# A change to a kernel

A Trainium2 kernel in raw Bass. Each change is traced through the code before it is run; then its result is given, and at the end why.

## The inputs

From the reference program:

~~~python
D_MODEL = 2048
BATCH = 1
SEQ = 256
DEPTH = 1
GMLP_WIDTH = 1024
GMLP_GROUPS = 8
GMLP_GROUP_DIM = GMLP_WIDTH // GMLP_GROUPS
CHUNK = 128
ATTN_HEADS = 8
HEAD_DIM = 128
ATTN_WIDTH = ATTN_HEADS * HEAD_DIM
Q_LORA_RANK = 512
IDX_HEADS = 16
IDX_HEAD_DIM = 64
IDX_ROPE_DIM = 32
INDEX_TOPK = 256
QUERY_BLOCK = 128
ROPE_THETA = 10000.0
FFN_HIDDEN = -(-8 * D_MODEL // (3 * 256)) * 256
N_MOD = 6
NORM_EPS = 1e-6
COL_UV = 0
COL_QLAT = COL_UV + 2 * GMLP_WIDTH
COL_K = COL_QLAT + Q_LORA_RANK
COL_V = COL_K + ATTN_WIDTH
COL_KIDX = COL_V + ATTN_WIDTH
COL_IDXW = COL_KIDX + IDX_HEAD_DIM
COL_GATE = COL_IDXW + IDX_HEADS
IN_COLS = COL_GATE + 2 * D_MODEL
DEPTH_2 = 2
N_A_LAYERS = DEPTH_2 // 2
N_B_LAYERS = DEPTH_2 - N_A_LAYERS
RMS_EPS = 1e-6
E_A = D_MODEL
POOL_WINDOWS = (2, 4, 8, 16)
N_POOL_GROUPS = len(POOL_WINDOWS)
POOL_GROUP_DIM = E_A // N_POOL_GROUPS
HEADS_PER_GROUP = D_MODEL // HEAD_DIM
DILATED_PAIRS = ((128, 1), (512, 4), (2048, 16))
NEG_INF = -1e30
def setup_inputs(seed=0):
    out = dict(first_inputs(seed))
    for name, value in second_inputs(seed + 1).items():
        if name != "x":
            out[name + "_2"] = value
    return out
def setup_inputs(seed=0):
    import zlib
    import numpy as np
    out = dict(_drawn_inputs(seed))
    spreads = {}
    factors = {'gmlp_ln_b': 8.0, 'kidx_ln_b': 5.438, 'norm_kv_2': 3.58, 'norm_b_2': 3.432}
    for name, (base, spread) in spreads.items():
        noise = np.random.default_rng([zlib.crc32(name.encode()), seed]).standard_normal(out[name].shape)
        drawn = base * np.exp(spread * noise) if base else spread * noise
        out[name] = __import__('jax').numpy.asarray(drawn.astype(out[name].dtype))
    for name, factor in factors.items():
        out[name] = (out[name] * factor).astype(out[name].dtype)
    return out
~~~

## The kernel

This version passes the check below. Parts that the changes do not touch are left out, as marked.

~~~python
from contextlib import ExitStack, contextmanager
import numpy as np
import concourse.bass as bass
from concourse import mybir
F32 = mybir.dt.float32
F32R = mybir.dt.float32r
BF16 = mybir.dt.bfloat16
ALU = mybir.AluOpType
ACT = mybir.ActivationFunctionType
AX_X = mybir.AxisListType.X
P = 128
TT = 2
T = TT * P
D = 2048
KD = D // P
N = 512
UNIT = 1024
RING = 4
# ... lines 19 to 23 left out
FFN = 5632
FT = FFN // N
FK = FFN // P
# ... lines 27 to 53 left out
HALF_TILES = KD // 2
# ... lines 55 to 63 left out
MERGE0, OUT0, FFN0 = GATES0 + 64, GATES0 + 96, GATES0 + 128
# ... lines 65 to 69 left out
FFN_MOD = 5
def spaced(first, units, n):
    return [first + i * units // n for i in range(n)]
LATE = spaced(GATES0 + 20, 44, 44) + spaced(MERGE0, 32, 30) + spaced(OUT0, 24, 22) + spaced(FFN0 + 8, 64, 32)
# ... lines 74 to 83 left out
assert LATE[RING_LATE - 1] < FFN0 <= LATE[RING_LATE]
MODS = {unit: 1 for unit in LATE[RING_LATE:]}
LATE_SUMS = [LATE[b * KD + KD - 1] + 3 * half for b in range(LATE_WIDE) for half in range(2)]
TAKES = [unit + 5 for unit in LATE_SUMS]
RING_MODS = START_UNITS + RING_LATE
# ... lines 89 to 91 left out
TILES_BEFORE_MERGE = TILES_BEFORE_GATES + 8
TILES_BEFORE_OUT = TILES_BEFORE_MERGE + 8
TILES_BEFORE_DOWN = TILES_BEFORE_OUT + 4 + 2 * FT
# ... lines 95 to 108 left out
class Counts:
    def __init__(self):
        self.n, self.turn, self.steps = {}, None, {}
    def at(self, name, div=1):
# ... lines 113 to 118 left out
    def up(self, name, k=1, div=1):
        self.n[name] = self.n.get(name, 0) + k
        return self.at(name, div)
# ... lines 122 to 125 left out
    def loop(self, engine, turns, **steps):
        first = dict(self.n)
        self.steps = steps
        with engine.Fori(0, turns) as turn:
            self.turn = turn
            yield turn
        self.turn, self.steps = None, {}
        done = {k: v - first.get(k, 0) for k, v in self.n.items() if v != first.get(k, 0)}
        assert done == steps, (done, steps)
        for k, s in steps.items():
            self.n[k] = first.get(k, 0) + turns * s
def two_blocks(nc, x_in, fm_in, row_in, table_in, mask1_in, mask2_in, pool_in, ws_in, kidx_in,
               wa, wb, wc, out):
    with ExitStack() as ctx:
        def sem(name):
            return ctx.enter_context(nc.semaphore(name))
# ... lines 142 to 148 left out
        raw = sb("raw", [P, RING, UNIT])
        hi = sb("hi", [P, RING, UNIT], F32R)
# ... lines 151 to 154 left out
        tok = sb("tok", [P, 2, TT, N])
# ... lines 156 to 179 left out
        sgt = sb("sgt", [P, TT, N])
        h_at = top[0]
        Hh = sb("Hh", [P, KD, T], F32R)
        Hl = sb("Hl", [P, KD, T], F32R)
# ... lines 184 to 217 left out
        top[0] = q_at + 12 * KB
        selb = sb("selb", [P, 384])
        kx = sb("kx", [P, TT, 80])
        mask1 = sb("mask1", [P, P])
        macc = sb("macc", [P, 2, UNIT])
        score = sb("score", [P, 384])
        wsT = sb("wsT", [P, 8, P])
# ... lines 225 to 230 stand in the diff
            (q_at, q_at + 4 * KB, free + 24 * KB, free + 28 * KB, free, free + 4 * KB))]
        late_raw = [sb(f"late_raw{i}", [P, UNIT], at=at) for i, at in enumerate(
            (q_at, q_at + 4 * KB, x_at, x_at + 8 * KB))]
        hidh = sb("hidh", [P, FK, T], F32R, at=free)
        hidl = sb("hidl", [P, FK, T], F32R, at=free + FK * T * 4)
        macc_end = sb("macc_end", [P, UNIT], at=free + 2 * FK * T * 4)
        fmix = sb("fmix", [P, TT, D], at=h_at)
# ... lines 238 to 248 left out
        sums = [u[:].rearrange("p a (b t) -> p (a b) t", b=2), tok[:, 0].rearrange("p a (b t) -> p (a b) t", b=2)]
# ... lines 250 to 260 left out
        assert max(end1, top[0], free + 2 * FK * T * 4 + UNIT * 4) <= nc.sbuf_usable_end, (
            end1, top[0], free + 2 * FK * T * 4 + UNIT * 4, nc.sbuf_usable_end)
# ... lines 263 to 280 left out
        memory_set = sem("memory_set")
        ws_ready = sem("ws_ready")
        unit_split = sem("unit_split")
        hi_ready = sem("hi_ready")
        unit_used = sem("unit_used")
        acc_free = [sem(f"acc_free{i}") for i in range(4)]
        tb_free = [sem(f"tb_free{i}") for i in range(4)]
        tok_ready = sem("tok_ready")
# ... lines 289 to 294 stand in the diff
        uv_summed = sem("uv_summed")
        z_ready = sem("z_ready")
        in_split = sem("in_split")
        in_hi = sem("in_hi")
        in_scaled = sem("in_scaled")
        var_ready = sem("var_ready")
        std_ready = sem("std_ready")
# ... lines 302 to 343 left out
        def cols(start, n):
            return bass.ds(start, n) if not isinstance(start, int) else slice(start, start + n)
        def vec(name, k, n=1):
            return fm[:, cols(k + FM[name], n)]
        def late_sums(block):
            if block >= LATE_WIDE - 2:
                return (macc_end, macc_tok)[block % 2][:]
            return macc[:, block % 2, :]
        def part_at(part, tt):
            if part < 2:
                return k_part[:, part, tt, :]
# ... lines 355 to 360 stand in the diff
            sp.dma_start(fm[:], fm_in).then_inc(fm_loaded, 16)
            c = Counts()
            def load(src):
                s = c.slot("unit", RING)
                unit = c.n.get("unit", 0)
                if RING <= unit < RING + FIRST_UNITS:
                    sp.wait_ge(unit_used, unit + 1)
                elif unit >= RING:
                    sp.wait_ge(unit_split, c.at("unit") - (RING - 1))
                sp.dma_start(raw[:, s, 0:src.shape[-1]], src).then_inc(raw_loaded[s], 16)
# ... lines 371 to 387 left out
            def stream(w, first, units):
                turns = (units - first) // RING
                with c.loop(sp, turns, unit=RING) as turn:
                    for j in range(RING):
                        load(w[bass.ds(turn * RING + (first + j), 1)].rearrange("a p n -> (a p) n"))
                for i in range(first + turns * RING, units):
# ... lines 394 to 403 left out
            for unit in range(FIRST_UNITS, FFN0):
# ... lines 405 to 409 left out
            stream(wa, RING_MODS + FFN0, STREAM)
# ... lines 411 to 418 left out
        def _(pool):
# ... lines 420 to 425 left out
            for tt in range(TT):
                ins = pool.tensor_scalar(kn[:, tt, :], kx[:, tt, 0:IDIM], mv[:, tt, 0:1], rstd[:, tt:tt + 1],
                                         ALU.subtract, ALU.mult)
# ... lines 429 to 436 left out
            pool.wait_ge(kn_step, 3)
            pool.tensor_tensor(kr[:, :, 0:ih], kn[:, :, ih:IROPE], iropeS[:, :, 0:ih], ALU.mult)
            pool.tensor_tensor(kr[:, :, ih:IROPE], kn[:, :, 0:ih], iropeS[:, :, ih:IROPE], ALU.mult)
            pool.tensor_copy(kd[:, :, IROPE:IDIM], kn[:, :, IROPE:IDIM])
            pool.tensor_tensor(kd[:, :, 0:IROPE], kn[:, :, 0:IROPE], iropeC[:], ALU.mult).then_inc(kn_step, 1)
            pool.wait_ge(kn_step, 4)
            pool.tensor_tensor(kd[:, :, 0:IROPE], kd[:, :, 0:IROPE], kr[:], ALU.add).then_inc(kn_step, 1)
# ... lines 444 to 449 stand in the diff
            def split(units, n_wide=UNIT):
                for _ in range(units):
                    n = 4 * 80 if c.n.get("unit", 0) in NARROW else n_wide
                    c.up("raw", MODS.get(c.n.get("unit", 0), 0))
                    r, s = c.slot("raw", RING), c.slot("unit", RING)
                    act.wait_ge(raw_loaded[r], c.at("raw", RING) * 16 + 16)
                    c.up("raw")
                    act.wait_ge(unit_used, c.at("unit") + 1)
                    act.activation(hi[:, s, 0:n], raw[:, r, 0:n], ACT.Copy).then_inc(hi_ready, 1)
                    c.up("unit")
            def split_to(unit, n=UNIT):
                split(unit - c.n.get("unit", 0), n)
            def tile_done(ahead=RING):
                act.wait_ge(unit_used, c.at("unit") + (RING - ahead))
# ... lines 464 to 466 left out
            def take_hi(dst, k, b, gain=None, last=True):
                if gain is None:
                    ins = act.activation(dst[:, cols(k, 2), :], tb[:, b, :].rearrange("p (k t) -> p k t", k=2), ACT.Copy)
                else:
                    for j in range(2):
                        ins = act.activation(dst[:, cols(k + j, 1), :], tb[:, b:b + 1, j * T:(j + 1) * T], ACT.Copy,
# ... lines 473 to 475 left out
            def take_hi_tile(dst, k, gain=None):
                for b in range(2):
                    act.wait_ge(tr_split, c.up("split"))
                    take_hi(dst, k + 2 * b, b, gain and (lambda j, b=b: gain(2 * b + j)))
            def copy_tile(dst, k):
                for b in range(2):
                    act.wait_ge(tr_copy, c.up("copy"))
                    act.activation(dst[:, cols(k + 2 * b, 2), :], tb[:, b, :].rearrange("p (k t) -> p k t", k=2),
                                   ACT.Copy).then_inc(tb_free[b], 1)
            def read_out(dst_of, pair, func=ACT.Copy, scaled=False):
                for tt in range(TT):
                    ins = act.activation(dst_of(tt), acc[:, 2 * pair + tt, :], func,
                                         scale=rstd[:, tt:tt + 1] if scaled else 1.0)
                    ins.then_inc(acc_free[2 * pair + tt], 1)
            def square_tile(pair, col):
                tile_done(3)
                for tt in range(TT):
                    act.activation(junk[:, tt, :], acc[:, 2 * pair + tt, :], ACT.Square,
                                   accum_out=ssqp[:, tt, cols(col, 1)]).then_inc(evac, 1)
# ... lines 495 to 501 left out
            def chunk(i):
                return slice(i * N, (i + 1) * N)
            def store_gate(i):
                act.wait_ge(row_ready, c.up("row"))
                act.activation(gate_row[:], tb[0:KD, 2, 0:P], ACT.Copy).then_inc(row_copied, 1)
# ... lines 507 to 512 left out
            def square_x():
                for i in range(2):
                    n = slice(i * D // 2, (i + 1) * D // 2)
# ... lines 516 to 521 left out
            def put_by(part):
                finished(4 if part == 0 else 2 + 2 * part + 1)
                for tt in range(TT):
                    b = 2 * (part % 2) + tt
                    act.activation(part_at(part, tt), acc[:, b, :], ACT.Copy).then_inc(acc_free[b], 1)
# ... lines 527 to 529 left out
            def scale_first():
# ... lines 531 to 534 left out
                act.activation(Hh[:, 0:2, :], xnT[:, 0:2, :], ACT.Copy).then_inc(in_hi, 1)
# ... lines 536 to 540 left out
            def scale_in(q):
# ... lines 542 to 546 left out
                act.activation(Hh[:, 4 * q:4 * q + 4, :], xnT[:, 4 * q:4 * q + 4, :], ACT.Copy).then_inc(in_hi, 1)
# ... lines 548 to 556 left out
            for n in (slice(0, D // 2), slice(D // 2, D)):
                for tt in range(TT):
                    act.activation(xn[:, tt, n], x[:, tt, n], ACT.Copy, scale=rstd[:, tt:tt + 1]).then_inc(start_normed, 1)
            for k in range(KD // 2):
                act.wait_ge(tr_copy, c.up("copy"))
                act.activation(xnT[:, 2 * k:2 * k + 2, :], tb[:, k % 3, :].rearrange("p (k t) -> p k t", k=2), ACT.Copy)\
# ... lines 563 to 567 left out
            c.up("raw", FIRST_UNITS)
# ... lines 569 to 599 left out
            act.activation(kxT[0:80, :], tb[0:80, 2, 0:T], ACT.Copy).then_inc(tb_free[2], 1)
            split_to(K3B)
            act.wait_ge(tr_copy, c.up("copy"))
            act.activation(kx[:], tb[:, 2, 0:TT * 80].rearrange("p (t n) -> p t n", t=TT), ACT.Copy).then_inc(tb_free[2], 1)
            split_to(K3B + 1)
            take_hi_tile(qlath, 0, lambda j: vec("qlat_g", j))
# ... lines 606 to 620 left out
            act.activation(kT2[0:64, 0, :], tb[0:64, 2, 0:T], ACT.Copy)
            act.activation(kT2[64:128, 1, :], tb[64:128, 2, 0:T], ACT.Copy).then_inc(tb_free[2], 1)
# ... lines 623 to 644 left out
            for upto in range(GATES0 + 10, MERGE0 + 6):
# ... lines 646 to 649 left out
                if since_exp == 0 and 0 <= exp_of < HEADS1:
                    for tt, at in ((0, slice(T, T + P)), (1, slice(0, T))):
# ... lines 652 to 655 left out
                if since_turn == 0 and 0 <= turn_of < HEADS1:
                    act.wait_ge(tr_copy, c.up("copy"))
                    act.activation(pt1[:], tb[:, 1, 0:384], ACT.Copy).then_inc(tb_free[1], 1)
                if 0 <= upto - TURN0 - 4 < 6:
                    act.wait_ge(tr_split, c.up("split"))
                    take_hi(Hh, 2 * (upto - TURN0 - 4), (upto - TURN0) % 2)
                if upto >= MERGE0 + 4:
                    act.wait_ge(tr_split, c.up("split"))
                    take_hi(Hh, 12 + 2 * (upto - MERGE0 - 4), upto % 2)
                if since == 0 and n >= 0:
                    finished(GATES0 + 8 * n + 7)
                    read_out(lambda tt: sg[:, tt, n * N:(n + 1) * N], n % 2, ACT.Sigmoid)
            for j in range(4):
# ... lines 669 to 672 left out
                take_hi_tile(mergedh, j * 4)
# ... lines 674 to 683 left out
            split_to(FFN0)
# ... lines 685 to 699 left out
            finished(FFN0 - 1)
# ... lines 701 to 709 left out
            def take_scaled(k):
                act.wait_ge(tr_split, c.up("split"))
# ... lines 712 to 714 left out
            def scale_x(i):
                for tt in range(TT):
                    ins = act.activation(mix[:, tt, chunk(i)], x[:, tt, chunk(i)], ACT.Copy, scale=rstd2[:, tt:tt + 1])
                ins.then_inc(xs_ready, 1)
            assert c.n["split"] == TURNED_BEFORE_FFN
            act.wait_ge(tr_split, c.up("split"))
            scaled_hi(0, 0, 0).then_inc(first_hi, 1)
            act.wait_ge(tr_split, c.up("split"))
# ... lines 723 to 725 left out
                take_scaled(k)
            act.wait_ge(half_rstd, c.up("rstd", 2 * TT))
            scale_x(2)
            split(1)
            take_scaled(3)
            split(1)
            scale_x(3)
# ... lines 733 to 752 stand in the diff
                if t == 0:
                    load_root()
                split(1)
            split(FK // 2 - RING)
            base = c.up("base")
            for tt in range(TT):
                if tt == 0:
                    act.wait_ge(half_done, c.up("half"))
                else:
                    tile_done(1)
# ... lines 763 to 767 left out
            def take_pair(k):
                act.wait_ge(tr_split, c.up("split"))
                take_hi(Hh, 2 * k, (k + 1) % 4, lambda j: vec("norm_a", 2 * k + j))
            def square_half(i, tt):
                n = slice(i * D // 2, (i + 1) * D // 2)
# ... lines 773 to 777 left out
            for kt in range(2):
                act.wait_ge(tr_split, c.up("split"))
                act.activation(Hh[:, kt, :], tb[:, kt, 0:T], ACT.Copy, scale=vec("norm_a", kt)).then_inc(first_normed, 1)
# ... lines 781 to 793 left out
            def pooled_group(g, first=8):
                split(first)
                tile_done()
                act.wait_ge(pool_split, g)
                read_out(lambda tt: u[:, tt, :], 0, scaled=True)
                for b in range(2):
                    act.wait_ge(u_turned, c.up("u_turned"))
                    act.activation(uT[:, 2 * b:2 * b + 2, :], tb[:, 2 + b, :].rearrange("p (k t) -> p k t", k=2), ACT.Copy)\
# ... lines 802 to 804 left out
                tile_done()
                read_out(lambda tt: sgt[:, tt, :], 1, ACT.Silu, scaled=True)
                split(4)
                take_hi_tile(zh, g * 4, lambda j: vec("scale_a", g * 4 + j))
            pooled_group(0, 8 + 4 - 9)
            with c.loop(act, 3, unit=20, raw=20, split=2, u_turned=2) as g:
                pooled_group(g + 1)
            c.n["acc0"] = c.n["acc1"] = TILES_BEFORE_OUT_A // 2
            split(1)
            with c.loop(act, 2, unit=16, raw=16, split=4, acc0=1, acc1=1) as i:
                for e in range(2):
                    split(7)
                    n = c.up(f"acc{e}")
                    for tt in range(TT):
                        act.wait_ge(acc_free[2 * e + tt], n + 1)
                        act.activation(x[:, tt, cols((i * 2 + e) * N, N)], tok[:, e, tt, :], ACT.Copy)
                        ins = act.activation(junk[:, tt, :], tok[:, e, tt, :], ACT.Square, accum_out=ssqp[:, tt, cols(i * 2 + e, 1)])
                    ins.then_inc(evac, 1)
                    for b in range(2):
                        act.wait_ge(tr_split, c.up("split"))
# ... lines 825 to 832 left out
            with c.loop(act, 4, unit=16, raw=16, copy=2) as i:
# ... lines 834 to 836 left out
                tile_done()
                read_out(lambda tt: v2[:, tt, cols(i * N, N)], 1, scaled=True)
                split(2)
            def take_queries(n):
                b, g = divmod(n, NG)
                split_to(QUERIES_AT[n] + 5)
                for bank in range(2):
                    act.wait_ge(tr_copy, c.up("copy"))
                    k = 2 * bank * NG + g
                    act.activation(qT2[b % 2][:, k:k + NG + 1:NG, :], tb[:, bank, :].rearrange("p (k t) -> p k t", k=2), ACT.Copy)\
                        .then_inc(tb_free[bank], 1)
            def exponents(head):
                split_to(SCORES_AT[head] + 5)
                for tt, at in ((1, slice(0, NG * T)), (0, slice(NG * T, NG * (T + P)))):
# ... lines 851 to 854 left out
            def take_keys(head):
                split_to(SCORES_AT[head] + 3 + 4)
                act.wait_ge(tr_copy, c.up("copy"))
                act.activation(pt2[:], tb[:, 3, 0:384], ACT.Copy).then_inc(tb_free[3], 1)
            def gate(i):
                split_to(GATE_B + 8 * i + 12)
                tile_done()
                read_out(lambda tt: sgt[:, tt, :], i % 2, ACT.Silu, scaled=True)
            for b in range(HEADS2 // Q_HEADS + 1):
# ... lines 864 to 876 left out
                else:
                    split_to(GATE_TURNED_AT[0] + 4)
                    take_hi_tile(Hh, 0)
# ... lines 880 to 887 left out
                else:
                    split_to(GATE_TURNED_AT[1] + 4)
                    take_hi_tile(Hh, 4)
# ... lines 891 to 898 left out
            take_hi_tile(Hh, 8)
            gate(3)
            take_hi_tile(Hh, 12)
# ... lines 902 to 906 left out
            for i in range(3):
                split(8)
                n = c.up(f"acc{i % 2}")
                for tt in range(TT):
                    act.wait_ge(acc_free[2 * (i % 2) + tt], n + 1)
# ... lines 912 to 918 left out
            for tt in range(TT):
                act.wait_ge(acc_free[2 + tt], n + 1)
# ... lines 921 to 930 left out
        def _(dve):
# ... lines 932 to 935 left out
            def split(units, n_wide=UNIT):
                for _ in range(units):
                    n = 4 * 80 if c.n.get("unit", 0) in NARROW else n_wide
                    if c.n.get("unit", 0) in TAKES:
                        add_up_block()
                    for q, kt in START_AT.get(c.n.get("unit", 0), ()):
                        start_unit(q, kt)
                    if c.n.get("unit", 0) in LATE:
                        late_unit(LATE.index(c.n["unit"]))
                    r, s = c.slot("raw", RING), c.slot("unit", RING)
                    dve.wait_ge(hi_ready, c.up("unit"))
                    dve.tensor_tensor(lo[:, s, 0:n], raw[:, r, 0:n], hi[:, s, 0:n].bitcast(F32), ALU.subtract)\
                        .then_inc(unit_split, 1)
                    c.up("raw")
            def split_to(unit, n=UNIT):
                split(unit - c.n.get("unit", 0), n)
            def tile_done(ahead=RING):
                dve.wait_ge(unit_used, c.at("unit") + (RING - ahead))
            def late_unit(i):
# ... lines 955 to 969 left out
                else:
                    s = c.slot("raw", RING)
                    dve.wait_ge(raw_loaded[s], c.at("raw", RING) * 16 + 16)
# ... lines 973 to 1021 left out
            def rotate(pair, dst, heads, dim, half, cos, sin, width=N, src=None):
# ... lines 1023 to 1025 left out
                for tt in range(TT):
# ... lines 1027 to 1034 left out
                    if src is None:
                        ins.then_inc(acc_free[2 * pair + tt], 1)
# ... lines 1037 to 1052 left out
            def take_lo_tile(dst, src_hi, k, gain=None, banks=(0, 1)):
                for i, b in enumerate(banks):
                    dve.wait_ge(tr_hi, c.up("hi"))
                    take_lo(dst, src_hi, k + 2 * i, b, gain and (lambda j, i=i: gain(2 * i + j)))
# ... lines 1057 to 1082 left out
            def start_rows(m):
                half, s = m // HALF_TILES, m % START_SLOTS
                dst = macc[:, 0, half * N:(half + 1) * N]
                first = m == (0, HALF_TILES + 1)[half]
# ... lines 1087 to 1153 left out
            dve.tensor_tensor(Hl[:, 0:2, :], xnT[:, 0:2, :], Hh[:, 0:2, :].bitcast(F32), ALU.subtract).then_inc(in_split, 1)
# ... lines 1155 to 1157 left out
            def add_part(q, part, pair, last):
                dve.wait_ge(unit_used, RING + last + 1)
                for tt in range(TT):
                    dve.wait_ge(acc_free[2 * (part % 2) + tt], part // 2 + 2)
                    dve.tensor_tensor(part_at(part, tt), acc[:, 2 * pair + tt, :], part_at(part, tt), ALU.add)                        .then_inc(acc_free[2 * pair + tt], 1)
# ... lines 1163 to 1185 left out
            for tt in range(TT):
                dve.wait_ge(acc_free[tt], (QUARTERS - 1) * PARTS // 2 + 2)
# ... lines 1188 to 1200 left out
            for tt in range(TT):
                dve.wait_ge(acc_free[tt], (QUARTERS - 1) * PARTS // 2 + 3)
# ... lines 1203 to 1213 left out
            def add_uv(part):
                last = UV3 + 4 * (part - 4) + 1
                add_part(QUARTERS - 1, part, 1, last)
                dve.wait_ge(acc_free[3], TILES_BEFORE_GATES // 2 - 4 + part - 3 + 1)
# ... lines 1218 to 1254 left out
            def gate_u(first):
                for g in range(first, first + 4):
# ... lines 1257 to 1265 left out
            diagonal = (slice(T, T + P), slice(P, T))
# ... lines 1267 to 1287 left out
            def attended(head):
                dve.wait_ge(o_ready, c.up("o"))
                for tt in range(TT):
                    ins = dve.tensor_scalar(O1[:, tt, cols(head * HD, HD)], tb[:, 2, tt * P:(tt + 1) * P],
# ... lines 1292 to 1307 left out
            for k in range(6):
                split_to(TURN0 + k + 5)
                dve.wait_ge(tr_hi, c.up("hi"))
                take_lo(Hl, Hh, 2 * k, k % 2)
            def merge_a(j):
                split_to(MERGE0 + 8 * j + 7)
                tile_done(3)
                for tt in range(TT):
                    dve.tensor_tensor(tok[:, j % 2, tt, :], acc[:, tt, :], sg[:, tt, cols(j * N, N)], ALU.mult)\
                        .then_inc(acc_free[tt], 1)
            def merge_b(j):
                split_to(MERGE0 + 8 * j + 11)
                tile_done(3)
                for tt in range(TT):
                    dve.tensor_tensor(sgt[:, tt, :], acc[:, 2 + tt, :], sg[:, tt, cols(j * N + D, N)], ALU.mult)\
                        .then_inc(acc_free[2 + tt], 1)
                for tt in range(TT):
                    dve.wait_ge(acc_free[2 + tt], j + (TILES_BEFORE_MERGE // 2 + 2))
                    ins = dve.tensor_tensor(tok[:, j % 2, tt, :], tok[:, j % 2, tt, :], sgt[:, tt, :], ALU.add)
                ins.then_inc(tok_ready, 1)
                split_to(MERGE0 + 8 * j + 14)
                take_lo_tile(mergedl, mergedh, j * 4)
            for k in range(2):
                split_to(MERGE0 + k + 5)
                dve.wait_ge(tr_hi, c.up("hi"))
                take_lo(Hl, Hh, 12 + 2 * k, k)
# ... lines 1334 to 1338 left out
            def gated_tile(dst, gains, pair, col):
                dve.wait_ge(gate_loaded, 16 if gains is gm1 else 32)
                for tt in range(TT):
                    dve.wait_ge(evac, c.up("evac"))
                    dve.tensor_tensor(dst[:, tt, cols(col, N)], acc[:, 2 * pair + tt, :], gains[:, cols(col, N)], ALU.mult)\
                        .then_inc(acc_free[2 * pair + tt], 1)
            def add_normed(src):
                sum_squares()
                rms(D)
                for n in (slice(0, D // 2), slice(D // 2, D)):
# ... lines 1349 to 1354 left out
            split_to(FFN0)
            add_bias(SCALE_F, 2 * KD)
            dve.scalar_tensor_tensor(fA[:], modfm[:, SCALE_F:SCALE_F + KD], 1.0, vec("g_pre_ffn", 0, KD), ALU.add, ALU.mult)
            base_of(slice(0, TT))
            dve.wait_ge(x_loaded, 16)
            c.up("half")
            def add_out(tt):
                dve.wait_ge(half_squared, c.up("squared"))
                dve.tensor_tensor(mix[:, tt, 3 * N:], acc[:, 2 + tt, :], gm1[:, 3 * N:], ALU.mult).then_inc(acc_free[2 + tt], 1)
                half_inverse(rstd, tt)
                dve.wait_ge(acc_free[2 + tt], TILES_BEFORE_OUT // 2 + 3)
# ... lines 1366 to 1373 left out
            def sum_x(tt):
                dve.wait_ge(half_squared, c.up("squared", 4) - 1)
                base_of(slice(tt, tt + 1))
# ... lines 1377 to 1383 left out
            def scaled(kt, b, at, k):
                return dve.tensor_scalar(sgt[:, k % 2, kt % 2 * T:(kt % 2 + 1) * T], tb[:, b, at:at + T], fA[:, kt:kt + 1],
                                         modfm[:, SHIFT_F + kt:SHIFT_F + kt + 1], ALU.mult, ALU.add)
            def split_x(k):
                return dve.tensor_tensor(Hl[:, 2 * k:2 * k + 2, :], sgt[:, k % 2, :].rearrange("p (k t) -> p k t", k=2),
                                         Hh[:, 2 * k:2 * k + 2, :].bitcast(F32), ALU.subtract)
            dve.wait_ge(tr_split, TURNED_BEFORE_FFN + 2)
# ... lines 1391 to 1393 left out
            dve.wait_ge(tr_hi, c.up("hi"))
            split_x(0).then_inc(tb_free[0], 1)
            dve.sem_inc(tb_free[1], 1)
            split(1)
            for k in range(1, KD // 2):
                dve.wait_ge(tr_hi, c.up("hi"))
                for j in range(2):
                    ins = scaled(2 * k + j, (k + 1) % 4, j * T, k)
# ... lines 1402 to 1423 stand in the diff
            c.up("half")
            def add_to(tt, n):
                dve.scalar_tensor_tensor(x[:, tt, n], fmix[:, tt, n], rstd[:, tt:tt + 1], x[:, tt, n], ALU.mult, ALU.add)\
                    .then_inc(x3_ready, 1)
            def last_chunk(tt):
                dve.tensor_tensor(fmix[:, tt, 3 * N:], acc[:, 2 + tt, :], gm2[:, 3 * N:], ALU.mult).then_inc(acc_free[2 + tt], 1)
            def take_pair(k):
                dve.wait_ge(tr_hi, c.up("hi"))
                take_lo(Hl, Hh, 2 * k, (k + 1) % 4, lambda j: vec("norm_a", 2 * k + j))
# ... lines 1433 to 1437 left out
            dve.wait_ge(acc_free[2], TILES_BEFORE_DOWN // 2 + 3)
# ... lines 1439 to 1441 left out
            add_to(1, slice(0, 2 * P))
            add_to(1, slice(2 * P, N))
            add_to(1, chunk(1))
            for kt in range(2):
                dve.wait_ge(first_normed, kt + 1)
                dve.scalar_tensor_tensor(Hl[:, kt, :], tb[:, kt, 0:T], vec("norm_a", kt), Hh[:, kt, :].bitcast(F32),
                                         ALU.mult, ALU.subtract).then_inc(tb_free[kt], 1)
# ... lines 1449 to 1452 left out
            dve.wait_ge(acc_free[3], TILES_BEFORE_DOWN // 2 + 3)
# ... lines 1454 to 1461 left out
            def pooled_group(g, first=8):
                window = WINDOWS[g]
                start = c.n["unit"] + first
                def split_one():
                    split(1, N if c.n["unit"] >= start + 4 else UNIT)
                split(first + 1)
# ... lines 1468 to 1481 left out
                dve.tensor_tensor(early, early, uT[:, :, 0:window - 1], ALU.subtract)
                chain(dve.scalar_tensor_tensor(late, late, 1.0 / window, uT[:, :, window - 1:], ALU.mult, ALU.subtract))
                split_one()
                chain(dve.tensor_copy(ph[:], now))
                dve.tensor_tensor(pl[:], now, ph[:].bitcast(F32), ALU.subtract).then_inc(pool_split, 1)
# ... lines 1487 to 1489 left out
                tile_done()
                for tt in range(TT):
                    dve.tensor_tensor(tok[:, 1, tt, :], tb[:, 2 + tt, :], sgt[:, tt, :], ALU.mult).then_inc(tb_free[2 + tt], 1)
                take_lo_tile(zl, zh, g * 4, lambda j: vec("scale_a", g * 4 + j))
# ... lines 1494 to 1497 left out
            with c.loop(dve, 2, unit=16, raw=16, hi=4) as i:
                for e in range(2):
                    split(7)
                    tile_done()
                    t = i * 2 + e
                    for tt in range(TT):
                        dve.tensor_tensor(tok[:, e, tt, :], acc[:, 2 * e + tt, :], x[:, tt, cols(t * N, N)], ALU.add)\
                            .then_inc(acc_free[2 * e + tt], 1)
                    for b in range(2):
                        k = t * 4 + 2 * b
                        dve.wait_ge(tr_hi, c.up("hi"))
                        take_lo(Hl, Hh, k, b, lambda j: vec("norm_kv", k + j), last=False)
# ... lines 1510 to 1521 left out
            with c.loop(dve, 4, unit=16, raw=16, copy=2, chain=2):
                split(5)
                tile_done(3)
                dve.wait_ge(tr_copy, c.at("copy"))
                c.up("copy", 2)
                rotate(0, lambda tt: tok[:, 0, tt, :], 4, HD, HD // 2, ropeC, ropeS)
# ... lines 1528 to 1530 left out
            def turn_queries(n):
# ... lines 1532 to 1534 left out
                rotate(n % 2, lambda tt: tok[:, 0, tt, :], 4, HD, HD // 2, ropeC, ropeS)
            def softmax(head):
# ... lines 1537 to 1539 left out
                masked_scores(att2, (
# ... lines 1541 to 1544 left out
                    ((1, slice(0, S1)), (0, slice(S1, S1 + NG * P))))
# ... lines 1546 to 1554 left out
            def attended(head):
                split_to(SCORES_AT[head] + 4 + 4)
                dve.wait_ge(o_ready, c.up("o"))
                for tt in range(TT):
                    ins = dve.tensor_scalar(O2[:, tt, cols(head * HD, HD)], tb[:, 2, tt * P:(tt + 1) * P], resum[:, tt:tt + 1],
                                            None, ALU.mult)
                ins.then_inc(tb_free[2], 1)
            def gated(i):
                split_to(GATE_B + 8 * i + 12)
                for tt in range(TT):
                    dve.wait_ge(acc_free[2 * (i % 2) + tt], (TILES_BEFORE_OUT_B - 4 + i) // 2 + 2)
                    ins = dve.tensor_tensor(tok[:, 0, tt, :], O2[:, tt, i * N:(i + 1) * N], sgt[:, tt, :], ALU.mult)
                ins.then_inc(tok_ready, 1)
            def gated_lo(i):
                split_to(GATE_TURNED_AT[i] + 5)
                take_lo_tile(Hl, Hh, 4 * i)
# ... lines 1571 to 1605 left out
            for i in range(3):
# ... lines 1607 to 1609 left out
                for tt in range(TT):
                    dve.tensor_tensor(x[:, tt, n], acc[:, 2 * (i % 2) + tt, :], x[:, tt, n], ALU.add)\
                        .then_inc(acc_free[2 * (i % 2) + tt], 1)
                dve.wait_ge(row_loaded, 6 * 16)
                for tt in range(TT):
                    dve.wait_ge(acc_free[2 * (i % 2) + tt], TILES_BEFORE_OUT_B // 2 + i // 2 + 2)
# ... lines 1616 to 1620 left out
            for tt in range(TT):
# ... lines 1622 to 1625 left out
                dve.tensor_tensor(x[:, tt, n], acc[:, 2 + tt, :], x[:, tt, n], ALU.add).then_inc(acc_free[2 + tt], 1)
# ... lines 1627 to 1632 left out
        def _(pe):
# ... lines 1634 to 1638 left out
            for b in range(4):
                pe.sem_inc(acc_free[b], 1)
# ... lines 1641 to 1652 left out
            def open_tile(pair, n=N):
                for tt in range(TT):
                    pe.wait_ge(acc_free[2 * pair + tt], c.at(f"acc{pair}") + 1)
                c.up(f"acc{pair}")
                return lambda tt: acc[:, 2 * pair + tt, 0:n]
            def unit(dst, h, l, k, kts, n, first, last, between=None):
# ... lines 1659 to 1661 left out
                pe.wait_ge(unit_split, c.at("raw"))
# ... lines 1663 to 1665 left out
            def tile(h, l, pair, units, n=N, kts=2, k=0, dst=None, before={}, after={}, between=None):
                if dst is None:
                    dst = open_tile(pair, n)
                for i in range(units):
                    if i in before:
                        before[i]()
                    unit(dst, h, l, k + kts * i, kts, n, i == 0, i == units - 1, between if i == 0 else None)
                    if i in after:
                        after[i]()
# ... lines 1675 to 1699 left out
            def read_out(pair):
                for tt in range(TT):
                    pe.wait_ge(acc_free[2 * pair + tt], c.at(f"acc{pair}") + 1)
            def taken(*banks):
# ... lines 1704 to 1717 left out
            def transpose_tok(slot, done):
                transpose_tile(lambda tt: tok[:, slot, tt, :], done)
            def turned(slot, done=tr_copy):
                pe.wait_ge(tok_ready, c.up("tok"))
# ... lines 1722 to 1735 left out
            def gate_rows_out(i):
                pe.wait_ge(gate_ready, i + 1)
                fill(2)
                pe.transpose(tb[0:KD, 2, 0:P], fG[:], ident[:]).then_inc(row_ready, 1)
# ... lines 1740 to 1779 left out
            def index_unit(q):
# ... lines 1781 to 1783 left out
                pe.wait_ge(unit_split, c.at("raw"))
# ... lines 1785 to 1826 left out
            for dst in first_parts:
                unit(dst, Hh, Hl, 2, 2, N, False, True)
            for part in range(2, PARTS):
                part_tile(0, part % 2, before={0: lambda: start_sum(1)} if part == PARTS - 1 else {})
            index_unit(0)
            for q in range(1, QUARTERS - 1):
                pe.wait_ge(in_split, q + 2)
                latent(q)
                for part in range(PARTS):
                    part_tile(q, part % 2, before={1: lambda: start_sum(q + 1)} if part == 6 else {})
# ... lines 1837 to 1842 left out
            def latent_turned():
                taken(0, 1)
                transpose_tok(0, tr_split)
# ... lines 1846 to 1851 left out
            def logits(q):
                if q == 0:
                    taken(0, 1, 2)
                if q == IH // 2:
                    taken(0, 1)
# ... lines 1857 to 1865 left out
            part_tile(q3, 0, after={1: index_weights})
            part_tile(q3, 1, after={0: latent_turned})
            part_tile(q3, 0, after={1: lambda: turned(1)})
            part_tile(q3, 1)
            tile(qlath, qlatl, 0, 2)
            part_tile(q3, 1, after={0: lambda: turned(0)})
            def keys_and_queries():
                index_keys()
                turned(1)
            tile(qlath, qlatl, 0, 2, after={0: keys_and_queries})
            part_tile(q3, 1, after={0: lambda: logits(0), 1: lambda: logits(1)})
            def query_turned(slot, q):
                turned(slot)
                logits(q)
            tile(qlath, qlatl, 0, 2, after={0: lambda: query_turned(0, 2), 1: lambda: logits(3)})
            part_tile(q3, 1, after={0: lambda: logits(4), 1: lambda: logits(5)})
            tile(qlath, qlatl, 0, 2, after={0: lambda: query_turned(1, 6), 1: lambda: logits(7)})
            part_tile(q3, 1, after={0: lambda: logits(8), 1: lambda: logits(9)})
            def spatial(first):
                if first == 0:
# ... lines 1886 to 1888 left out
                for g in range(first, first + 4):
# ... lines 1890 to 1907 left out
            def output(head):
                taken(1)
                fill(2)
                vh = lambda tt: v[:, tt, cols(head * HD, HD)]
# ... lines 1912 to 1914 left out
            def after_gate(u):
                if u == GATES0:
                    turned(0)
# ... lines 1918 to 1931 left out
            def turn_y(k):
                if k < 4:
                    src = lambda tt, j: z[:, tt, GW + (2 * k + j) * P:GW + (2 * k + j + 1) * P]
                else:
                    if k % 2 == 0:
                        taken(2)
                    src = lambda tt, j: O1[:, tt, (2 * k - 8 + j) * P:(2 * k - 7 + j) * P]
                transpose_pair(src, k % 2, tr_split)
                split_y.append((tb_free[k % 2], c.at(f"tb{k % 2}") + 1))
            for n in range(HEADS1):
                tile(Hh, Hl, n % 2, 8, after={i: (lambda u=GATES0 + 8 * n + i: after_gate(u)) for i in range(8)})
            def when_split(units):
                return {j: (lambda j=j: pe.wait_ge(*units[j])) for j in range(len(units))}
            split_now = lambda: taken(0, 1)
            tile(Hh, Hl, 0, 4, before=when_split(split_y[0:4]), after={0: lambda: turn_y(6), 1: lambda: turn_y(7)})
            tile(Hh, Hl, 1, 4, k=8, before=when_split(split_y[4:8]))
            for j in range(1, 4):
                tile(Hh, Hl, 0, 4, after={2: lambda: turned((j - 1) % 2, tr_split)})
                tile(Hh, Hl, 1, 4, k=8, after={0: lambda: gate_rows_out(0)} if j == 2 else {})
            hooks = {2: lambda: turned(1, tr_split)}
            for t in range(3):
                tile(mergedh, mergedl, t % 2, 8, before={6: split_now} if t == 0 else {}, after=hooks if t == 0 else {})
            assert LATE_SUMS[2 * (LATE_WIDE - 2) - 1] < FFN0 - RING
            tile_by_halves(mergedh, mergedl, 1, 8)
            read_out(0)
# ... lines 1957 to 1959 left out
            def turn_x(k):
# ... lines 1961 to 1965 left out
                transpose_pair(lambda tt, j: mix[:, tt, (2 * k + j) * P:(2 * k + j + 1) * P], b, tr_split)
                split_by.append((tb_free[b], c.at(f"tb{b}") + 1))
            pe.wait_ge(xn_ready, 3)
            for k in range(2):
                fill(k)
                for tt in range(TT):
                    ins = pe.transpose(tb[:, k, tt * P:(tt + 1) * P], mix[:, tt, k * P:(k + 1) * P], ident[:])
                ins.then_inc(tr_split, 1)
            split_by.append((tb_free[0], c.at("tb0") + 1))
            turn_x(1)
# ... lines 1976 to 2000 stand in the diff
                    tile_by_halves(hidh, hidl, 1, FK // 2)
            pe.wait_ge(mod_taken, c.at("late") + SUMS)
            read_out(0)
            keep_warm(0, 9, hidh, hidl)
            split_by = []
            def turn_x3(k):
                pe.wait_ge(x3_ready, 6 + k // 2)
                b = (k + 1) % 4
                transpose_pair(lambda tt, j: x[:, tt, (2 * k + j) * P:(2 * k + j + 1) * P], b, tr_split)
                split_by.append((tb_free[b], c.at(f"tb{b}") + 1))
            pe.wait_ge(x3_ready, 4 + 1)
            for k in range(2):
# ... lines 2013 to 2015 left out
                ins.then_inc(tr_split, 1)
            split_by.append((tb_free[0], c.at("tb0") + 1))
            second_x3 = tb_free[1], c.at("tb1") + 1
            turn_x3(1)
            turn_x3(2)
            def pooling_group(g, before={}, after={}, between=None):
                def pooled():
                    read_out(0)
# ... lines 2024 to 2029 left out
                tile(Hh, Hl, 0, 8, before=before, after=after, between=between)
                tile(Hh, Hl, 1, 8, after={0: pooled})
                tile(ph, pl, None, 4, kts=1, dst=lambda tt: tb[:, 2 + tt, :], before={0: group_banks})
            def last_group():
                taken(2, 3)
                transpose_tok(1, tr_split)
            pooling_group(0, before={k: (lambda k=k: pe.wait_ge(*split_by[k])) for k in range(KD // 2)},
                          after={k: (lambda k=k: turn_x3(k + 3)) for k in range(KD // 2 - 3)},
                          between=lambda: pe.wait_ge(*second_x3))
            with c.loop(pe, 3, unit=20, raw=20, acc0=1, acc1=1, tb0=1, tb1=1, tb2=2, tb3=2) as g:
                pooling_group(g + 1, after={1: last_group})
            with c.loop(pe, 2, unit=16, raw=16, acc0=1, acc1=1, tb0=2, tb1=2):
                for e in range(2):
                    def last_tile():
                        taken(2, 3)
                        read_out(1 - e)
                        transpose_tok(1 - e, tr_split)
                    tile(zh, zl, e, 8, before={6: split_now}, after={1: last_tile})
            def last_out():
                read_out(1)
                transpose_tok(1, tr_split)
            tile(Hh, Hl, 0, 8, before={6: split_now}, after={1: last_out})
            tile(Hh, Hl, 1, 8, after={1: lambda: turned(0)})
            with c.loop(pe, 3, unit=16, raw=16, acc0=1, acc1=1, tb0=1, tb1=1, tok=1):
                tile(Hh, Hl, 0, 8)
                tile(Hh, Hl, 1, 8, after={1: lambda: turned(0)})
            def turned_queries(n):
                pe.wait_ge(tok_ready, c.up("tok"))
# ... lines 2058 to 2076 left out
            def output(head):
                taken(3)
# ... lines 2079 to 2083 left out
            def attention_after(unit):
# ... lines 2085 to 2095 left out
                if unit in GATE_TURNED_AT:
                    turned(0, tr_split)
            for t in range(Q_TILES + 4):
                tile(hbh, hbl, t % 2, 8, after={i: (lambda u=QB + 8 * t + i: attention_after(u)) for i in range(8)})
            for t in range(4):
                if t == 0:
                    tile(Hh, Hl, 0, 8, before={6: split_now}, after={1: lambda: turned(0, tr_split)})
                elif t < 3:
                    tile(Hh, Hl, t % 2, 8)
                else:
                    tile_by_halves(Hh, Hl, 1, 8)
# ... lines 2107 to 2125 left out
def _layout(a):
# ... lines 2127 to 2174 left out
    stream, at, first = [wmod[0:RING_MODS], wa[0:min(MODS)]], RING_MODS, min(MODS)
    for unit in sorted(MODS):
        stream += [wa[first:unit], wmod[at:at + 1]]
        at, first = at + 1, unit
# ... lines 2179 to 2199 left out
~~~

## The check

Each version is built for the chip and then run in the instruction-level simulator with its race detector on. The run must end, and the outputs must be finite and agree with the reference within bounds. A version can fail by a data race, a semaphore race, a deadlock, NaN or inf, wrong values, a read of memory that it has not written, or a refusal by the build. The simulator fills memory that was never written with NaN and refuses most reads of bytes that still belong to an earlier tile.

## Change 1, to the kernel above

~~~diff
--- before.py
+++ after.py
@@ -225,6 +225,7 @@
         macc_tok = sb("macc_tok", [P, UNIT], at=tok_at + TT * N * 4)
         gate_row = sb("gate_row", [KD, P])
         gate_rows = nc.dram_tensor("gate_rows", (2, KD, P), F32, kind="Internal").ap()
+        hid_rows = nc.dram_tensor("hid_rows", (P, 4, TT * P), F32, kind="Internal").ap()
         end1 = top[0]
         z = sb("z", [P, TT, D], at=x_at)
         start_raw = [sb(f"start_raw{i}", [P, UNIT], at=at) for i, at in enumerate(
@@ -289,6 +290,11 @@
         tr_split = sem("tr_split")
         tr_hi = sem("tr_hi")
         tr_copy = sem("tr_copy")
+        hid_blocks = sem("hid_blocks")
+        hid_stored = sem("hid_stored")
+        hid_turned = sem("hid_turned")
+        hid_hi = sem("hid_hi")
+        hid_split = sem("hid_split")
         u_turned = sem("u_turned")
         u_taken = sem("u_taken")
         pool_split = sem("pool_split")
@@ -355,6 +361,10 @@
             if part < 4:
                 return v[:, tt, (part - 2) * N:(part - 1) * N]
             return z[:, tt, (part - 4) * N:(part - 3) * N]
+        blocks_out = sgt[:].rearrange("p a (j m) -> p (a j) m", j=2)
+        blocks_in = tok[:, 0].rearrange("p a (i m) -> p (a i) m", i=2)
+        def turned_half(tt):
+            return blocks_in[:, :, tt * P:(tt + 1) * P].rearrange("p i (k t) -> p k i t", k=4)
         block = ctx.enter_context(nc.Block())
         @block.sync
         def _(sp):
@@ -444,6 +454,13 @@
             pool.tensor_scalar(kx[:, :, IDIM:], kx[:, :, IDIM:], IDX_SCALE, None, ALU.mult)
             pool.wait_ge(kn_step, 5)
             pool.tensor_copy(kd[:, :, IDIM:], kd[:, :, 0:IDIM]).then_inc(kidx_ready, 1)
+            for n in range(FT):
+                pool.wait_ge(hid_blocks, n + 1)
+                pool.dma_start(hid_rows[:, :, :], blocks_out).then_inc(hid_stored, 16)
+                pool.wait_ge(hid_stored, 16 * (n + 1))
+                for j in range(4):
+                    pool.dma_start(blocks_in[32 * j:32 * j + 32, :, :], hid_rows[:, j, :].rearrange("(i c) m -> c i m", i=4))\
+                        .then_inc(hid_turned, 16)
         @block.scalar
         def _(act):
             c = Counts()
@@ -733,20 +750,29 @@
             for k in range(4, KD // 2):
                 take_scaled(k)
                 split(1)
-            def hidden(n, first=8):
-                split(first)
+            def hidden_hi(n, turned):
+                act.wait_ge(hid_turned, turned)
+                for tt in range(TT):
+                    act.activation(hidh[:, cols(n * 4, 4), tt * P:(tt + 1) * P].rearrange("p k (i t) -> p k i t", i=4),
+                                   turned_half(tt), ACT.Copy).then_inc(hid_hi, 1)
+            def hidden(n, turned):
+                split(16)
+                hidden_hi(n, turned)
                 tile_done()
                 read_out(lambda tt: sgt[:, tt, :], 0, ACT.Silu)
-                split(8)
-                take_hi_tile(hidh, n * 4)
-            hidden(0, FFN0 + 12 - c.n["unit"])
-            for n in range(1, FFN_MOD):
-                hidden(n)
-            with c.loop(act, FT - FFN_MOD, unit=16, raw=16, split=2) as n:
-                hidden(n + FFN_MOD)
+            split_to(FFN0 + 12)
+            tile_done()
+            read_out(lambda tt: sgt[:, tt, :], 0, ACT.Silu)
+            for n in range(FFN_MOD - 1):
+                hidden(n, 64 * (n + 1))
+            with c.loop(act, FT - FFN_MOD, unit=16, raw=16) as n:
+                hidden(n + (FFN_MOD - 1), n * 64 + 64 * FFN_MOD)
+            split(8)
             store_gate(1)
             split(4)
             load_gate(gm2, 1)
+            split(4)
+            hidden_hi(FT - 1, 64 * FT)
             for t in range(3):
                 split(FK // 2 - (5 if t == 0 else 1))
                 square_tile(t % 2, t)
@@ -1402,22 +1428,39 @@
                 chain(ins)
                 split_x(k).then_inc(tb_free[(k + 1) % 4], 1)
                 split(1)
-            def hidden(n, units=16):
-                split(units - 2)
+            def hidden_lo(n, taken):
+                for tt in range(TT):
+                    dve.wait_ge(hid_hi, taken + tt + 1)
+                    at = slice(tt * P, (tt + 1) * P)
+                    four = lambda ap: ap.rearrange("p k (i t) -> p k i t", i=4)
+                    ins = dve.tensor_tensor(four(hidl[:, cols(n * 4, 4), at]), turned_half(tt),
+                                            four(hidh[:, cols(n * 4, 4), at].bitcast(F32)), ALU.subtract)
+                ins.then_inc(hid_split, 1)
+            def hidden(units=6):
+                split(units)
                 tile_done(2)
                 for tt in range(TT):
                     dve.tensor_tensor(tok[:, 0, tt, :], acc[:, 2 + tt, :], sgt[:, tt, :], ALU.mult).then_inc(acc_free[2 + tt], 1)
-                split(2)
-                take_lo_tile(hidl, hidh, n * 4)
-            hidden(0, FFN0 + 20 - c.n["unit"])
+                n = c.up("hidden")
+                for tt in range(TT):
+                    dve.wait_ge(acc_free[2 + tt], n + (TILES_BEFORE_OUT // 2 + 3))
+                for tt in range(TT):
+                    ins = dve.transpose(blocks_out[:, :, tt * P:(tt + 1) * P].rearrange("p j (k t) -> p j k t", k=4),
+                                        tok[:, 0, tt, :].rearrange("p (k j c) -> p j k c", k=4, j=4))
+                ins.then_inc(hid_blocks, 1)
+                split(10)
+            hidden(FFN0 + 18 - c.n["unit"])
             for n in range(1, FFN_MOD):
-                hidden(n)
+                hidden_lo(n - 1, TT * (n - 1))
+                hidden()
             add_bias(GATE_F, KD)
             gated_gain(GATE_F, "g_post_ffn")
-            with c.loop(dve, FT - FFN_MOD, unit=16, raw=16, hi=2) as n:
-                hidden(n + FFN_MOD)
+            with c.loop(dve, FT - FFN_MOD, unit=16, raw=16, hidden=1) as n:
+                hidden_lo(n + (FFN_MOD - 1), n * TT + TT * (FFN_MOD - 1))
+                hidden()
+            hidden_lo(FT - 1, TT * (FT - 1))
             for t in range(3):
-                split(FK // 2 - (t == 0))
+                split(FK // 2 - (9 if t == 0 else 0))
                 gated_tile(fmix, gm2, t % 2, t * N)
             split(FK // 2 - RING + 1)
             base_of(slice(0, TT))
@@ -1976,25 +2019,19 @@
             turn_x(2)
             keep_warm(0, 3, mergedh, mergedl)
             def next_hidden():
-                def hidden():
-                    read_out(1)
-                    transpose_tok(0, tr_split)
-                tile(Hh, Hl, 0, 8, after={1: hidden})
+                tile(Hh, Hl, 0, 8)
                 tile(Hh, Hl, 1, 8)
             tile(Hh, Hl, 0, 8, before={k: (lambda k=k: pe.wait_ge(*split_by[k])) for k in range(KD // 2)},
                  after={k: (lambda k=k: turn_x(k + 3)) for k in range(KD // 2 - 3)})
             tile(Hh, Hl, 1, 8)
             for n in range(FFN_MOD - 1):
                 next_hidden()
-            with c.loop(pe, FT - FFN_MOD, unit=16, raw=16, acc0=1, acc1=1, tb0=1, tb1=1):
+            with c.loop(pe, FT - FFN_MOD, unit=16, raw=16, acc0=1, acc1=1):
                 next_hidden()
-            def last_hidden():
-                read_out(1)
-                transpose_tok(0, tr_split)
-                gate_rows_out(1)
             for t in range(4):
                 if t == 0:
-                    tile(hidh, hidl, 0, FK // 2, before={FK // 2 - 2: split_now}, after={1: last_hidden})
+                    tile(hidh, hidl, 0, FK // 2, before={i: (lambda n=n: pe.wait_ge(hid_split, n)) for i, n in ((0, FT - 1), (FK // 2 - 2, FT))},
+                         after={1: lambda: gate_rows_out(1)})
                 elif t < 3:
                     tile(hidh, hidl, t % 2, FK // 2)
                 else:
~~~

### Trace

1. The hunks in order.
 - Setup adds the DRAM tensor `hid_rows` (128,4,256) and semaphores `hid_blocks`, `hid_stored`, `hid_turned`, `hid_hi`, `hid_split`.
 - Views: `blocks_out` is `sgt` as [128,4,256]. `blocks_in` is `tok[:,0]` as [128,4,256]. `turned_half(tt)` is [128,k,i,32].
 - Pool gains 11 rounds of one store and four loads.
 - ACT's `hidden` now takes the previous tile from `tok`. Its split counts change, and a `split(8)` and a `split(4)` appear around the gate code.
 - DVE's `hidden` adds two transposes. `hidden_lo` replaces `take_lo_tile`, and t == 0 of the down tiles splits FK//2 - 9.
 - PE drops the hidden transposes and their tb0/tb1 steps, and waits on `hid_split` inside the first down tile.

2. Layout. The transpose reads `tok` as [p,j,k,c], column 128k+32j+c. It writes `sgt` at [32i+c, j, 128tt+32k+t] for token 128tt+32i+t. The store keeps that order. Load j takes rows (i c) to partitions 32j+c, giving `blocks_in[32j+c, i, 128tt+32k+t]`. `turned_half` then yields [p,k,i,t], and the target `hidh[:, 4n+k, 128tt+32i+t]` is feature 128k+p of that token. The index map is right. Partition moves occur only through dim 0 of the SBUF side, as the Trainium skill's DMA rules require.

3. Are the new operands legal? Every DMA end is SBUF or DRAM and there is no cast. The DVE transpose is SBUF to SBUF in 32x32 blocks, with both inner extents 32. The Trainium skill does not give its limits on pattern rank or on 4-byte elements, so a small doubt stays open.

4. Ordering in one round, n = 0. DVE multiplies into `tok` and waits `acc_free[2+tt]` >= n + TILES_BEFORE_OUT//2 + 3, where `c.up("hidden")` gives 1. With the initial 1 and two OUT tiles on this pair, the value before the first multiply is TILES_BEFORE_OUT//2 + 3, so the wait demands exactly this multiply. The transpose therefore reads landed `tok` and overwrites an already read `sgt`.
 `hid_blocks` 1 starts the store. `pool.wait_ge(hid_stored, 16 * (n + 1))` orders the loads behind it, and ACT waits the full 64 of `hid_turned`. Four DMAs share that semaphore, but the next four cannot start before `hid_blocks` 2, which lies behind `hid_hi`, itself behind 64. No early fill is possible.

5. Reuse of `sgt`, `tok` and `hid_rows`. ACT's next Silu comes after `hidden_hi`'s wait, hence after the store read `sgt`. DVE's next multiply into `tok` comes after `hidden_lo`, which waited for both ACT reads. The next store to `hid_rows` is behind the same chain. In the loop, n = 0 waits 64*5 = 320 for tile 4, and the last trip waits 640 for tile 9. Tile 10 waits 704. DVE's loop waits start at 2*4+1 = 9, the right `hid_hi`. These all agree.

6. Unit counts, relative to FFN0, before the down tiles. `RING + last + 1` in `add_part` shows that `unit_used` equals units used plus 4.
 - ACT: `split_to(FFN0 + 12)` gives 12. Four `hidden` calls give 76, past the last MODS unit 70. Six loop trips give 172.
 - DVE: 18, then 28. Four more give 92, past the last take at 78. Six trips give 188.
 First trips: ACT `hidden(0)` goes to 28, needing 24 used. DVE's multiply is at 18 and it continues to 28, so PE can reach 24. ACT's Silu waits for 24 used and proceeds. DVE then reaches 34, needing ACT, which is free to split to 44. A middle trip repeats this shifted by 16.

7. PE entry to the down tile at unit 176. `hid_split` >= 10 is met by `hidden_lo(9)`, before DVE's last `hidden`. `store_gate(1)` on ACT at 180 needs PE past unit index 177. DVE reaches 178 before its last multiply and continues to 188, so this opens. `hid_split` 11 is wanted at tile index 20, unit 196. `hidden_lo(10)` comes on DVE at 188 and ACT's `hidden_hi` also at 188, so this opens too.

8. Do the counts after that agree? FK//2 = 22, and the first down tile is units 176 to 197.
 Before the change, ACT stood at 180 after the loop and 184 after `split(4)`. The t == 0 `split(FK // 2 - 5)`, 17 units, gave 201. `square_tile` calls `tile_done(3)`, waiting `unit_used` >= 201+1 = 202, which is 198 used: exactly the end of the tile. DVE was at 180 + 21 = 201.
 After the change, ACT has 172, `split(8)` to 180, `split(4)` to 184, and the new `split(4)` to 188. The line `split(FK // 2 - (5 if t == 0 else 1))` is untouched, so it adds 17 and gives 205. DVE's line did change: 188 + (22 - 9) = 201. The two engines now disagree by four units.

9. Does the disagreement block or only delay? ACT splits its last unit, index 204, under `unit_used` >= 205, so 201 used. PE can use indices 0 to 200, because DVE has split 201. The loader can fetch index 204 because it needs 201 split. So ACT can reach 205.
 `square_tile` then waits `unit_used` >= 205 + 1 = 206, meaning 202 used. PE's unit index 201 needs `pe.wait_ge(unit_split, ...)` at DVE's 202nd split. DVE has done 201 and stands in `gated_tile` at `dve.wait_ge(evac, c.up("evac"))`. `evac` is incremented only by the Square behind ACT's wait. ACT waits for PE, PE for DVE and DVE for ACT.

10. Could an unseen line break the cycle? An unseen split in `store_gate` or `load_gate` would raise the passing version's count as well, making its wait later than the tile end; it would not lower the new one. The extra four come wholly from printed lines. Even without the evac cycle, ACT would ask for four units more than DVE and the stream supply.

11. Remaining places. Loop step dictionaries match: ACT unit/raw, DVE unit/raw/hidden, PE without tb0/tb1. Removing `take_hi_tile`, `take_lo_tile` and `transpose_tok` together keeps `tr_split`, `tr_hi` and `tb_free` in step. `split_now` goes with them.

12. Forecast. The data path, the orderings and the hidden tiles all hold. At the first down tile, ACT is four units ahead, its wait exceeds the attainable value by one on every schedule, and a three-engine cycle closes. The only earlier risk is a build refusal of the transpose pattern, which nothing printed supports. The run is expected to stop in a deadlock.

Verdict before the run: it deadlocks (chance of passing: 4 in 100).

### Result

The version deadlocked.

~~~text
DeadlockException: Deadlock detected!
simulate(): machine quiescent with 58 timeline(s) still parked — deadlock:
  core 0 I-13625: parked on SemWait { wait: SyncWait { sync_type: semaphore, id: 130, ant_name: Some("unit_split"), wait_mode: sem_ge_imm, wait_value: Some(446), wait_reg: None }, receive_overhead_ns: 29 }
  core 0 I-1
~~~

## Trying a fix

Steps 8 and 9 found this: the new `split(4)` leaves `split(FK // 2 - (5 if t == 0 else 1))` four units too long. The cut message's `unit_split` wait for 446 is likely PE's 202nd split after FFN0. The repair must end ACT at 201, like DVE, so 9 replaces 5.

~~~diff
--- before.py
+++ after.py
@@ -775,5 +775,5 @@
             hidden_hi(FT - 1, 64 * FT)
             for t in range(3):
-                split(FK // 2 - (5 if t == 0 else 1))
+                split(FK // 2 - (9 if t == 0 else 1))
                 square_tile(t % 2, t)
                 if t == 0:
~~~

ACT now goes from 188 to 201 and `tile_done(3)` asks `unit_used` for 202, which the tile's 198 used units supply, so Square can raise `evac` and DVE goes on. Later splits are relative and stand as in the passing version. The hidden tiles already ran to this point; what remains is a wrong value or an ordering in the left-out tail, which the counts on printed lines do not suggest. Chance of passing: 88 in 100.

The patched version passed the check.

The run confirms that ending ACT's first down-tile split at 201 cures the deadlock. The patched version was not run on a chip. The patch adds no order and gives up no part of the change. It leaves PE's 202nd split as a likely reading, because `GATES0` rests on left-out lines. "Later splits are relative" is false: ACT later calls `split_to(QUERIES_AT[n] + 5)`, which counts to a fixed unit.

## Why change 1 failed

The rule comes from the code's own counts: ACT may wait in `tile_done` before a Square only for units that DVE has split before it waits for that Square. Before the change both engines reached this tile's wait with the same total, 201, and ACT's wait fell exactly at the tile's end. The semaphore waits are real instructions, so a chip would hang as well (not run).

The trace in hindsight. The forecast and its cause were right. Steps 8 and 9 decided it, and both hold on a recount.

Step 10's last sentence is not supported: four units more than DVE is right, but the stream goes on past the down tiles, and ACT's later `split_to` calls count to fixed units, so nothing printed shows a shortage. The verdict does not need it. Step 6 infers the offset of four in `unit_used` from `RING + last + 1`.

The patched version settles step 3's doubt for the build and simulator only: the transpose patterns are accepted. It also bears out the index map of step 2 and the round ordering of steps 4 and 5 in simulation. The trace named no second fault, and the run showed none.

To carry over. When a change shifts how many ring units an engine has split before a shared tile, recount every engine's running total up to the next `tile_done`, including split lines that the change leaves untouched. Compare the awaited count with what every other splitter can reach before it waits for the engine that is waiting.
